# A change to a kernel

A Trainium2 kernel in raw Bass. Each change is traced through the code before it is run; then its result is given, and at the end why.

## The inputs

From the reference program:

~~~python
D_MODEL = 1024
BATCH = 1
SEQ = 512
DEPTH = 1
HG_HEADS = 4
HG_KDIM = 128
HG_VDIM = 128
HG_WIDTH = HG_HEADS * HG_KDIM
HG_CHUNK = 64
ATT_GROUPS = ((128, 1), (512, 4), (2048, 16))
ATT_HEADS_PER_GROUP = 4
ATT_HEAD_DIM = 128
N_ATT_HEADS = ATT_HEADS_PER_GROUP * len(ATT_GROUPS)
ATT_QKV_WIDTH = N_ATT_HEADS * ATT_HEAD_DIM
ATT_WIDTH = ATT_HEADS_PER_GROUP * ATT_HEAD_DIM
ATT_BLOCK = 128
ALIBI_MAX = 8.0
COL_WIDTHS = (HG_WIDTH, HG_WIDTH, HG_HEADS * HG_VDIM, HG_HEADS * HG_VDIM,
              ATT_QKV_WIDTH, ATT_QKV_WIDTH, ATT_QKV_WIDTH, D_MODEL, D_MODEL)
IN_COLS = sum(COL_WIDTHS)
D_FF = 2816
CONV_W = 3
N_MOD = 6
EPS = 1e-6
kernel_name = "hybrid_hgrn2_dilated_attn_convffn_adaln"
_drawn_inputs = setup_inputs
def setup_inputs(seed: int = 0) -> dict:
    key = jax.random.key(seed)
    ks = jax.random.split(key, 18)
    nrm = jax.random.normal
    f32 = jnp.float32
    D = D_MODEL
    return {
        "x": nrm(ks[0], (BATCH, SEQ, D), f32),
        "c": nrm(ks[1], (BATCH, D), f32),
        "w_ada": nrm(ks[2], (DEPTH, D, N_MOD * D), f32) * (0.5 * D ** -0.5),
        "b_ada": nrm(ks[3], (DEPTH, N_MOD * D), f32) * 0.01,
        "g_norm_mix": 1.0 + 0.02 * nrm(ks[4], (DEPTH, D), f32),
        "w_in": nrm(ks[5], (DEPTH, D, IN_COLS), f32) * D ** -0.5,
        "lb_logits": 0.1 * nrm(ks[6], (DEPTH + 1, HG_WIDTH), f32),
        "g_hg_norm": 1.0 + 0.02 * nrm(ks[7], (DEPTH, HG_HEADS, HG_VDIM), f32),
        "w_branch_a": nrm(ks[8], (DEPTH, HG_HEADS * HG_VDIM, D), f32) * (HG_HEADS * HG_VDIM) ** -0.5,
        "w_branch_b": nrm(ks[9], (DEPTH, ATT_WIDTH, D), f32) * ATT_WIDTH ** -0.5,
        "w_out": nrm(ks[10], (DEPTH, D, D), f32) * D ** -0.5,
        "g_norm_ffn": 1.0 + 0.02 * nrm(ks[11], (DEPTH, D), f32),
        "w_up": nrm(ks[12], (DEPTH, D, 2 * D_FF), f32) * D ** -0.5,
        "conv_w": nrm(ks[13], (DEPTH, CONV_W, D_FF), f32) * CONV_W ** -0.5,
        "conv_b": 0.01 * nrm(ks[14], (DEPTH, D_FF), f32),
        "w_down": nrm(ks[15], (DEPTH, D_FF, D), f32) * D_FF ** -0.5,
        "g_final": 1.0 + 0.02 * nrm(ks[16], (D,), f32),
    }
def setup_inputs(seed=0):
    import zlib
    import numpy as np
    out = dict(_drawn_inputs(seed))
    spreads = {}
    factors = {'b_ada': 3.143,
     'g_norm_mix': 4.412,
     'lb_logits': 8.0,
     'g_hg_norm': 7.074,
     'g_norm_ffn': 13.767,
     'conv_b': 39.059,
     'g_final': 8.287}
    for name, (base, spread) in spreads.items():
        noise = np.random.default_rng([zlib.crc32(name.encode()), seed]).standard_normal(out[name].shape)
        drawn = base * np.exp(spread * noise) if base else spread * noise
        out[name] = __import__('jax').numpy.asarray(drawn.astype(out[name].dtype))
    for name, factor in factors.items():
        out[name] = (out[name] * factor).astype(out[name].dtype)
    return out
~~~

## The kernel

This version passes the check below. Parts that the changes do not touch are left out, as marked.

~~~python
from contextlib import ExitStack
import numpy as np
import concourse.bass as bass
from concourse import mybir
F32 = mybir.dt.float32
F32R = mybir.dt.float32r
I8 = mybir.dt.int8
ALU = mybir.AluOpType
ACT = mybir.ActivationFunctionType
AX_X = mybir.AxisListType.X
P = 128
D = 1024
S = 512
KT = D // P
TT = S // P
# ... lines 16 to 24 left out
FT = D_FF // P
# ... lines 26 to 33 left out
U_GA = U_HG + 2
U_GB = U_GA + 4
U_A = U_GB + 4
U_B = U_A + 2
U_OUT = U_B + 2
U_UP = U_OUT + 4
U_DOWN = U_UP + FT
STEPS = FT // 2
# ... lines 42 to 44 left out
SLOTS = 6
# ... lines 46 to 54 left out
SLOT_HVT = 6
SLOT_KDT, SLOT_UPD, SLOT_O, SLOT_SS = 13, 14, 15, 16
# ... lines 57 to 62 stand in the diff
for _u in range(MOD_SLOT, MOD_SLOT + 11):
    _n = MOD_FIRST + sum(len(v) for v in MOD_UNITS.values())
# ... lines 65 to 71 left out
def plan_banks():
    uses, table, turn = [0] * 8, {}, {"gemm": 0, "small": 0, "rows": 0, "start": 0, "mod1": 0, "fourth": 0, "zero": 0, "one": 0, "turn": 0, "out": 0}
    def use(name, pool):
# ... lines 75 to 78 left out
        turn[pool] += 1
        table[name] = (b, uses[b])
# ... lines 81 to 94 stand in the diff
            for t in range(TT):
                use(("out", (u - U_OUT) // 2, t), "out")
        for name in small_products(u):
            use(name, "small")
    for half in range(2):
# ... lines 100 to 153 left out
BANKS = plan_banks()
# ... lines 155 to 162 left out
def layer_kernel(nc, x, c, w_ada, b_ada, g_norm_mix, w_in, lb_logits, g_hg_norm, w_branch_a, w_branch_b, w_out,
                 g_norm_ffn, w_up, conv_w, conv_b, w_down, g_final, out):
    with ExitStack() as ctx:
        BASE = 16512
        def at(name, kb, shape, dt=F32):
            return nc.alloc_sbuf_tensor_at(name, shape, dt, offset=BASE + int(kb * KB))
# ... lines 169 to 182 stand in the diff
        hq = at("hq", 0, [P, HEADS, S])
        hk = at("hk", 8, [P, HEADS, S])
# ... lines 185 to 214 left out
        gates_dram = nc.dram_tensor("gates", (2 * KT, P), F32, kind="Internal").ap()
# ... lines 216 to 257 left out
        def small(name, cols, rows=P, dt=F32):
# ... lines 259 to 263 left out
        ones = small("ones", P)
# ... lines 265 to 274 left out
        mod = small("mod", 48)
        csig = small("csig", 8)
        csilu = small("csilu", 8)
        lbd = small("lbd", 4)
        lb = small("lb", 4)
        oml = small("oml", 4)
        a1 = small("a1", 8)
# ... lines 282 to 288 left out
        rstd = small("rstd", 12)
# ... lines 290 to 297 left out
        bank = [ctx.enter_context(nc.psum_tensor(f"bank{i}", [P, 512], F32)) for i in range(8)]
        def sem(name):
            return ctx.enter_context(nc.semaphore(name))
        full = [sem(f"bank_full{b}") for b in range(8)]
        free = [sem(f"bank_free{b}") for b in range(8)]
# ... lines 303 to 309 stand in the diff
        mix2hi_done, mix2lo_done = sem("mix2hi_done"), sem("mix2lo_done")
        dn_diff, dnhi_done, dnlo_done, dn_used = (
# ... lines 312 to 315 left out
        x_in_s = [sem(f"x_landed{t}") for t in range(TT)]
        x_again = sem("x_again")
        c_in, vec_in = sem("c_in"), sem("vec_in")
        landings = [sem(f"landings{i}") for i in range(2 * (KT // 2))]
        pair_done = sem("ada_pair_summed")
# ... lines 321 to 331 left out
        csig_done, lbd_done = sem("csig_done"), sem("lbd_done")
        lb_done = sem("lb_done")
        sq_done = sem("sq_done")
        rstd_done = sem("rstd_done")
        xn_done = [sem("xn_act"), sem("xn_dve")]
        xn2_done = [sem(f"xn_ffn_tile{t}") for t in range(TT)]
        h2_tmp_done, h2_hi_done = sem("h2_tmp_done"), sem("h2_hi_done")
        h2_lo_done = [[sem(f"h2_lo_{eng}_half{half}") for eng in ("dve", "pool")] for half in range(2)]
        h_hi_done = sem("h_hi_done")
        h_lo_done = [sem(f"h_lo{k}") for k in range(KT)]
# ... lines 342 to 344 left out
        h_tmp_done = sem("h_tmp_done")
# ... lines 346 to 365 left out
        def claim(eng, name):
            b, n = BANKS[name]
            if n:
                eng.wait_ge(free[b], n)
            return bank[b]
        def filled(ins, name):
            ins.then_inc(full[BANKS[name][0]], 1)
        def ready(eng, name):
            b, n = BANKS[name]
            eng.wait_ge(full[b], n + 1)
            return bank[b]
        def release(ins, name):
            ins.then_inc(free[BANKS[name][0]], 1)
        def evacuated(eng, name):
            b, n = BANKS[name]
            eng.wait_ge(free[b], n + 1)
        def up_over(eng, name, i=STEPS - 1):
# ... lines 383 to 398 stand in the diff
        def h2_part(half, k):
            return h_tmp2[k // 2 % 2][:, k % 2, HALF[half]]
# ... lines 401 to 404 left out
        def h2_low_wait(eng, half, k):
            eng.wait_ge(h2_lo_done[half][h2_low_engine(half, k)], h2_low_count(half, k))
# ... lines 407 to 411 left out
        def cols_of(w, c0):
            return w[0][:, bass.ds(c0, 256)].rearrange("(k p) c -> p k c", p=P)
        def unit_source(u):
            if u < U_PAIR:
                return cols_of(w_in, 256 * u)
            if u < U_HG:
                p, what = divmod(u - U_PAIR, 3)
                return cols_of(w_in, (C_AQ, C_AK, C_AV)[what] + 256 * p)
            if u < U_GA:
                return cols_of(w_in, C_HG + 256 * (u - U_HG))
            if u < U_A:
                return cols_of(w_in, C_GATES + 256 * (u - U_GA))
            if u < U_OUT:
                w, j = (w_branch_a, u - U_A) if u < U_B else (w_branch_b, u - U_B)
                return w[0][:, 512 * j:512 * j + 512].rearrange("(k p) c -> p k c", p=P)
            c, kh = divmod(u - U_OUT, 2)
            return w_out[0][512 * kh:512 * kh + 512, 512 * c:512 * c + 512].rearrange("(k p) c -> p k c", p=P)
# ... lines 429 to 432 left out
        def _(sp):
            def load_unit(u, src, slot):
                sp.wait_ge(hi_done, u - 1)
                sp.wait_ge(lo_done, u - 1)
                width = src.shape[2]
                sp.dma_start(raw[slot][:, :].rearrange("p (k c) -> p k c", c=width), src).then_inc(raw_in[slot], 16)
            def gate_row(w):
                src = gates_dram[KT * w:KT * (w + 1), :].rearrange("(a k) p -> a (k p)", a=1)
                sp.dma_start((g1_row, g2_row)[w][:, :], src.broadcast_to([P, D])).then_inc(gate_in[w], 16)
            def group_rows(h):
                sp.dma_start(wg[h % 2][:, :, :], wg_dram[h:h + 1].broadcast_to([P, NG, S])).then_inc(wg_in[h % 2], 16)
# ... lines 444 to 472 stand in the diff
                    sp.dma_start(gates_dram, gates[:, :]).then_inc(gates_out, 16)
# ... lines 474 to 493 left out
                for n in MOD_UNITS.get(u - 1, ()):
                    if n >= MOD_FIRST + 2:
                        sp.wait_ge(part_done, n - MOD_FIRST - 1)
                    sp.dma_start(ada2[n % 2][:, :, :], cols_of(w_ada, 256 * n)).then_inc(ada2_in[n % 2], 16)
            def down_rows(i):
                return w_down[0][bass.ds(i * 256, 256), :].rearrange("(k p) c -> p k c", p=P)
            def load_down(i):
                sp.dma_start(dn_raw[:, :].rearrange("p (k c) -> p k c", k=2), down_rows(i)).then_inc(landings[SLOTS], 16)
# ... lines 502 to 549 left out
        def _(pool):
            n_chain = [0]
            def link(ins):
                n_chain[0] += 1
                ins.then_inc(pchain, 1)
                pool.wait_ge(pchain, n_chain[0])
# ... lines 556 to 577 left out
            def build_masks(levels):
                for j in levels:
                    half = 1 << j
                    nb = P // (2 * half)
                    for a in range(2):
                        m = masks[:, j, a, :].rearrange("p (blk tok) -> p blk tok", blk=nb)
                        link(pool.memset(masks[:, j, a, :], 1.0))
                        select(m, [[-2 * half, nb], [0, half]], -half * a, 1)
                        ins = pool.affine_select(out=m, in_=m, compare_op=ALU.is_ge, fill=0.0, base=half * a + half - 1,
                                                 pattern=[[2 * half, nb], [0, half]], channel_multiplier=-1)
                    ins.then_inc(masks_done, 1)
            def low_h(k):
                pool.wait_ge(h_hi_done, k + 1)
                whole_h(pool, k)
                pool.tensor_tensor(h_lo[:, k, :], h_part(k), h_hi[:, k, :].bitcast(F32),
                                   ALU.subtract).then_inc(h_lo_done[k], 1)
# ... lines 594 to 601 left out
            def low_part(u, slot):
                pool.wait_ge(hi_done, u + 1)
                for i in range(4):
                    cols = slice(512 * i, 512 * i + 512)
                    ins = pool.tensor_tensor(wlo[slot][:, cols], raw[slot][:, cols], whi[slot][:, cols].bitcast(F32),
                                             ALU.subtract)
                ins.then_inc(lo_done, 1)
            pool.wait_ge(sq_done, TT)
# ... lines 610 to 631 stand in the diff
                low_part(2 * i + 6, 0)
                low_part(2 * i + 7, 1)
            low_part(U_UP, 0)
# ... lines 635 to 662 left out
            def last_root(t):
                col = slice(2 * TT + t, 2 * TT + t + 1)
                first, last = sorted((0, 1), key=lambda half: rows_after(t, half))
                pool.wait_ge(sq_done, TT + rows_after(t, first))
                link(pool.tensor_scalar(ssq[:, col], ssp[:, 2 * t + first:2 * t + first + 1], 1.0, EPS, ALU.mult, ALU.add))
                pool.wait_ge(sq_done, TT + rows_after(t, last))
                link(pool.tensor_tensor(ssq[:, col], ssq[:, col], ssp[:, 2 * t + last:2 * t + last + 1], ALU.add))
                pool.tensor_tensor(rstd[:, col], ssq[:, col], mhalf[:, 0:1], ALU.pow).then_inc(root_last, 1)
# ... lines 671 to 681 left out
        def _(act):
            def high_part(slot, landed):
                act.wait_ge(raw_in[slot], landed - 16)
                act.activation(whi[slot][:, :], raw[slot][:, :], ACT.Copy).then_inc(hi_done, 1)
            def unit_high(u):
                if u >= U_OUT + 2:
# ... lines 688 to 690 left out
                    else:
# ... lines 692 to 699 stand in the diff
            rows(vec_rows, B_ADA, b_ada.rearrange("l (k p) -> (l k) p", p=P), 48)
            rows(vec_rows, G_MIX, g_norm_mix.rearrange("l (k p) -> (l k) p", p=P), 8)
            rows(vec_rows, G_FFN, g_norm_ffn.rearrange("l (k p) -> (l k) p", p=P), 8)
            rows(vec_rows, G_HG, g_hg_norm.rearrange("l h p -> (l h) p"), 4)
            rows(vec_rows, LB, lb_logits.rearrange("l (k p) -> (l k) p", p=P), 8)
            rows(conv_rows, 0, conv_w.rearrange("l j (k p) -> (l j k) p", p=P), 66)
            rows(conv_rows, 66, conv_b.rearrange("l (k p) -> (l k) p", p=P), 22)
            b = ready(act, "cT")
            act.activation(csig[:, :], b[:, 0:KT], ACT.Sigmoid).then_inc(csig_done, 1)
# ... lines 709 to 732 stand in the diff
            evacuated(act, "cT")
            for t in range(TT):
# ... lines 735 to 753 stand in the diff
                        b = ready(act, ("hvT", t))
                        release(act.activation(hv[:, t, :], b[:, :], ACT.Copy), ("hvT", t))
# ... lines 756 to 766 left out
                if u == SLOT_O + 1:
                    for h in range(HEADS):
                        b = ready(act, ("o", h))
                        src, dst = (a.rearrange("p (pr two tok) -> p pr two tok", two=2, tok=P)
# ... lines 771 to 780 left out
                if u == SLOT_SS + 2:
                    for h in range(HEADS):
                        evacuated(act, ("ss", h))
                        act.activation(o_rs[:, h, :], o_rs[:, h, :], ACT.Exp, scale=-0.5).then_inc(rs_done, 1)
# ... lines 785 to 915 left out
            def xn_again(t, cols):
                act.wait_ge(rstd_done, 2 + t)
                act.activation(xn_ffn[:, t, cols], x1[:, t, cols], ACT.Copy,
                               scale=rstd[:, TT + t:TT + t + 1]).then_inc(xn2_done[t], 1)
            def high_pair(half, j):
                k = 2 * j
                act.wait_ge(h2_tmp_done, half * KT // 2 + j + 1)
                act.activation(h_hi[:, k, HALF[half]], h2_part(half, k), ACT.Copy).then_inc(h2_hi_done, 1)
# ... lines 924 to 927 left out
                release(act.activation(h2_part(half, k), b[:, 256:512], ACT.Identity, scale=a2[:, k:k + 1],
                                       bias=mod[:, 24 + k:25 + k]), ("xT2", half, j))
# ... lines 930 to 936 stand in the diff
            high_part(1, 8 * (U_UP + 2))
            for j in range(KT // 2):
                high_pair(1, j)
            CW = convc[:, :]
            def first_tap(i):
                for t in range(2):
                    bk, n = BANKS[f"gate{t}"]
                    act.wait_ge(full[bk], i + (n + 1))
                    act.activation(gated_up[:, t, :], bank[bk][:, :], ACT.Identity,
                                   scale=CW[:, bass.ds(2 * i + (2 * FT + t), 1)],
                                   bias=CW[:, bass.ds(2 * i + (3 * FT + t), 1)]).then_inc(conv0_done, 1)
# ... lines 948 to 1011 left out
            def square(t, half):
                act.wait_ge(x2_done, rows_after(t, half))
                cols = slice(512 * half, 512 * half + 512)
                act.activation(x2_squares[:, t, cols], x1[:, t, cols], ACT.Square, scale=D ** -0.5,
                               accum_out=ssp[:, 2 * t + half:2 * t + half + 1]).then_inc(sq_done, 1)
# ... lines 1017 to 1026 left out
        def _(pe):
            def mm(o, lhsT, rhs, start=True, stop=True, **kw):
                return pe.matmul(o, lhsT, rhs, start=start, stop=stop, **kw)
# ... lines 1030 to 1035 left out
            def vector_rows():
# ... lines 1037 to 1039 left out
                filled(transpose(b[:, N_VEC:N_VEC + 88], conv_rows[:, :]), "vec")
            def modulation(b, col, n, sums):
                pe.wait_ge(part_done, n - MOD_FIRST + 1)
                for t in range(2):
# ... lines 1044 to 1060 stand in the diff
            def unit_parts(u, slot, width):
                pe.wait_ge(lo_done, u + 1)
                return [w[slot][:, :].rearrange("p (k c) -> p k c", c=width) for w in (whi, wlo)]
# ... lines 1064 to 1078 left out
            def turned(half):
                for j in range(KT // 2):
                    b = claim(pe, ("xT2", half, j))
                    for i in range(4):
                        k, t = 2 * j + i // 2, 2 * half + i % 2
                        if j == 0 and i < 2:
                            pe.wait_ge(xn2_done[t], 1)
# ... lines 1086 to 1092 stand in the diff
                kts = KT if u < U_A else HEADS
                pe.wait_ge(hi_done, u + 1)
# ... lines 1095 to 1108 left out
                pe.wait_ge(lo_done, u + 1)
# ... lines 1110 to 1113 left out
            def out_products(u):
                c, kh = divmod(u - U_OUT, 2)
                parts = unit_parts(u, u % 2, 512)
# ... lines 1117 to 1129 left out
            def products(u):
                if u >= U_OUT:
                    return out_products(u)
                hT = (h_hi, h_lo)
                n = tiles_of(u)
                width = 512 if U_A <= u < U_OUT else 256
                if u < U_OUT:
# ... lines 1137 to 1143 stand in the diff
                    b = claim(pe, ("g", u, t))
                    if u >= U_A:
                        ins = feature_tile(b[:, :], parts, t * P, (ya_hi, ya_lo) if u < U_B else (yb_hi, yb_lo), HEADS)
                    elif n == 4:
# ... lines 1148 to 1164 left out
            def small(u):
# ... lines 1166 to 1222 left out
                for p in range(PAIRS):
# ... lines 1224 to 1248 left out
                    if u == s + 2:
# ... lines 1250 to 1255 left out
                        for hh in range(2):
# ... lines 1257 to 1260 left out
                            for n, (q, k) in enumerate(blocks):
                                first = n == 0 or blocks[n - 1][0] != q
                                last = n == len(blocks) - 1 or blocks[n + 1][0] != q
# ... lines 1264 to 1273 left out
                if u in (SLOT_STAT, SLOT_STAT + 1):
                    name, src = (("mT", nmax), ("sT", ssum))[u - SLOT_STAT]
# ... lines 1276 to 1281 left out
                if u == SLOT_GATES:
                    pe.wait_ge(gp_done, 1)
                    b = claim(pe, "gates")
                    filled(transpose(b[0:2 * KT, 0:P], gp[:, :]), "gates")
                if u - 1 in MOD_UNITS:
                    b = claim(pe, ("mod2", u - 1))
# ... lines 1288 to 1339 stand in the diff
                return [BANKS[f"{name}{t}"] for t in range(2)]
            def up_step(bks, parts, k, cols, last):
                for t, (bk, _) in enumerate(bks):
                    ins = three_passes(bank[bk][:, cols], [a[:, k, t * P:(t + 1) * P] for a in parts],
# ... lines 1344 to 1346 left out
            def up_tiles(name, half, i):
                parts = unit_parts(2 * i + U_UP + half, half, 256)
# ... lines 1349 to 1352 left out
            def first_values():
                hi, lo = (w[1][:, :].rearrange("p (k c) -> p k c", c=256) for w in (whi, wlo))
                pe.wait_ge(hi_done, U_UP + 2)
                for bk, n in two_banks("val"):
                    pe.wait_ge(free[bk], n)
                for k in range(KT):
                    for t, (bk, _) in enumerate(two_banks("val")):
                        for a in (h_hi, h_lo):
                            mm(bank[bk][:, :], hi[:, k, t * P:(t + 1) * P], a[:, k, :], k == 0 and a is h_hi, False,
                               skip_group_check=True)
                pe.wait_ge(lo_done, U_UP + 2)
# ... lines 1364 to 1440 left out
        def _(dve):
            n_chain = [0]
            def link(ins):
                n_chain[0] += 1
                ins.then_inc(dchain, 1)
                dve.wait_ge(dchain, n_chain[0])
            tt, ts, stt = dve.tensor_tensor, dve.tensor_scalar, dve.scalar_tensor_tensor
# ... lines 1448 to 1452 left out
            def partial_sums(unit, sums):
                for k in range(KT):
                    dst = sums if k % 2 == 0 else unit[:, 1, :]
# ... lines 1456 to 1459 left out
                    else:
                        ins = ts(dst, unit[:, k, :], sc, None, ALU.mult)
                    ins.then_inc(part_chain[k % 2], 1)
                    n_part[k % 2] += 1
# ... lines 1464 to 1491 stand in the diff
                link(tt(b[:, 2:4], b[:, 2:4], vec[:, G_MIX + 2 * j:G_MIX + 2 * j + 2], ALU.mult))
                tt(a1[:, cols], b[:, 2:4], weighted_bias[:, cols], ALU.add).then_inc(mod1_done, 1)
                release(tt(mod[:, cols], b[:, 0:2], vec[:, B_ADA + 2 * j:B_ADA + 2 * j + 2], ALU.add), ("mod1", j))
            def low_h(k):
                dve.wait_ge(h_hi_done, k + 1)
                whole_h(dve, k)
                tt(h_lo[:, k, :], h_part(k), h_hi[:, k, :].bitcast(F32), ALU.subtract).then_inc(h_lo_done[k], 1)
# ... lines 1499 to 1504 left out
            release(dve.tensor_copy(convc[:, :], b[:, N_VEC:N_VEC + 88]), "vec")
# ... lines 1506 to 1523 stand in the diff
                b = ready(dve, ("xT2", half, k // 2))
                if k >= 4:
                    h2_low_wait(dve, half, k - 4)
                ts(h2_part(half, k), b[:, 0:256], a2[:, k:k + 1], mod[:, 24 + k:25 + k], ALU.mult, ALU.add).then_inc(h2_tmp_done, 1)
            def small_results(u):
                if u == SLOT_DIAG:
                    for h in range(HEADS):
                        dve.wait_ge(f_done, h + 1)
                        q, kk, dst = (a[:, h, :].rearrange("p (pr two tok) -> p pr two tok", two=2, tok=P)
                                      for a in (hq, hk, qk))
                        tt(dst[:, :, 0, :], q[:, :, 0, :], kk[:, :, 0, :], ALU.mult)
                        tt(dst[:, :, 1, ::-1], q[:, :, 1, :], kk[:, :, 1, :], ALU.mult).then_inc(qk_done, 1)
# ... lines 1536 to 1542 left out
                if u - 2 in MOD_UNITS:
# ... lines 1544 to 1550 left out
                    tt(mod[:, cols], mod[:, cols], vec[:, cols], ALU.add).then_inc(mod2_done, 1)
# ... lines 1552 to 1883 left out
            CW = convc[:, :]
            def taps(i):
                for t in range(2):
# ... lines 1887 to 1889 left out
                    stt(tt_, bank[bk][:, 0:S - 1], CW[:, bass.ds(2 * i + (FT + t), 1)], tt_, ALU.mult,
                        ALU.add).then_inc(tap_done, 1)
                    dve.wait_ge(tap_done, 2 * i + t + 1)
                    tt_ = gated_up[:, t, 2:S]
# ... lines 1894 to 1900 stand in the diff
                for t in range(2):
                    bk, n = BANKS[f"val{t}"]
                    dve.wait_ge(full[bk], i + (n + 1))
                    dve.wait_ge(gelu_done, 2 * i + t + 1)
                    tt(gated_up[:, t, :], gated_up[:, t, :], bank[bk][:, :], ALU.mult).then_inc(free[bk], 1)
# ... lines 1906 to 1909 left out
            def mixes(i):
# ... lines 1911 to 1913 left out
                def one(tile):
# ... lines 1915 to 1919 left out
                tt(one(mix2[1]), e1, e0, ALU.subtract).then_inc(mix_done, 1)
# ... lines 1921 to 1929 left out
            def slot_sum(n):
                s_ = sl_raw[n % SLOTS]
                dve.wait_ge(landings[n % SLOTS], landed(n))
# ... lines 1933 to 2034 left out
def kernel(**inputs):
# ... lines 2036 to 2039 left out
    for name in _INS:
        a = np.ascontiguousarray(inputs[name])
        arrays[f"in_{name}_dram"] = a
        args.append(nc.dram_tensor(f"in_{name}_dram", a.shape, mybir.dt.from_np(a.dtype), kind="ExternalInput").ap())
    shape, dtype = _OUT
    args.append(nc.dram_tensor("out_dram", shape, mybir.dt.from_np(np.dtype(dtype)), kind="ExternalOutput").ap())
# ... lines 2046 to 2048 left out
~~~

## The check

Each version is built for the chip and then run in the instruction-level simulator with its race detector on. The run must end, and the outputs must be finite and agree with the reference within bounds. A version can fail by a data race, a semaphore race, a deadlock, NaN or inf, wrong values, a read of memory that it has not written, or a refusal by the build. The simulator fills memory that was never written with NaN and refuses most reads of bytes that still belong to an earlier tile.

## Change 1, to the kernel above

~~~diff
--- before.py
+++ after.py
@@ -57,6 +57,7 @@
 SLOT_STAT = U_PAIR + 3 * PAIRS + 2
 SLOT_BC = SLOT_STAT + 3
 MOD_FIRST = 8
+GROWN = 3
 OUT_HALVES = ((2, 0), (2, 1), (3, 0), (3, 1))
 MOD_SLOT, MOD_TWICE = 17, (19, 20, 22, 23, 26)
 MOD_UNITS = {}
@@ -81,14 +82,14 @@
         uses[b] += 1
     use("cT", "mod1")
     use("vec", "rows")
-    for k, pool in enumerate(("start", "start", "zero", "one", "fourth", "rows", "start", "start")):
+    for k, pool in enumerate(("start", "start", "zero", "one", "rows", "fourth", "zero", "one")):
         use(("xT", 0, k), pool)
     for j in range(KT // 2):
         use(("mod1", j), "mod1")
-    for u, t, pool in ((0, 0, "gemm"), (0, 1, "gemm"), (1, 0, "gemm"), (1, 1, "fourth")):
+    for u, t, pool in ((0, 0, "rows"), (0, 1, "fourth"), (1, 0, "zero"), (1, 1, "one"), (2, 0, "start"), (2, 1, "start")):
         use(("g", u, t), pool)
     for u in range(U_UP):
-        if u >= 2:
+        if u >= GROWN:
             for t in range(tiles_of(u)):
                 use(("g", u, t), "gemm")
         if u >= U_OUT and (u - U_OUT) % 2 == 0:
@@ -169,14 +170,16 @@
         raw = [at(f"w_raw{i}", 120 + 8 * i, [P, 2048]) for i in range(2)]
         whi = [at(f"w_hi{i}", 136 + 8 * i, [P, 2048], F32R) for i in range(2)]
         wlo = [at(f"w_lo{i}", 152 + 8 * i, [P, 2048], F32R) for i in range(2)]
-        raw.append(at("w_raw_2", 48, [P, 2048]))
-        whi.append(at("w_hi_2", 64, [P, 2048], F32R))
-        wlo.append(at("w_lo_2", 72, [P, 2048], F32R))
+        raw += [at("w_raw_2", 108, [P, 2048]), at("w_raw_3", 48, [P, 2048])]
+        whi += [at("w_hi_2", 24, [P, 2048], F32R), at("w_hi_3", 64, [P, 2048], F32R)]
+        wlo += [at("w_lo_2", 108, [P, 2048], F32R), at("w_lo_3", 72, [P, 2048], F32R)]
+        def slot_of(u):
+            return u if u <= GROWN else u % 2
         h_hi = at("h_hi", 168, [P, KT, S], F32R)
         h_lo = at("h_lo", 184, [P, KT, S], F32R)
         x_in = at("x_in", 0, [P, TT, D])
         xn_in = at("xn_in", 16, [P, TT, D])
-        x_turned = at("x_turned", 0, [P, 4, S])
+        x_turned = at("x_turned", 0, [P, 6, S])
         ada = [at(f"ada{j}", 32 + 16 * j, [P, KT, 512]) for j in range(KT // 2)]
         part = at("part", 96, [P, 2, 512])
         h_tmp = at("h_tmp", 100, [P, 4, S])
@@ -303,7 +306,7 @@
         raw_in = [sem(f"raw_in{i}") for i in range(2)]
         hi_done = sem("hi_done")
         share_in = [sem(f"share_in{j}") for j in range(KT // 2)]
-        hi_share, lo_share = sem("hi_share"), sem("lo_share")
+        hi_share, lo_share, early_share = sem("hi_share"), sem("lo_share"), sem("early_share")
         lo_done = sem("lo_done")
         own_hi_done, own_lo_done = sem("own_hi_done"), sem("own_lo_done")
         mix_done, mixhi_done, mixlo_done = sem("mix_done"), sem("mixhi_done"), sem("mixlo_done")
@@ -383,16 +386,37 @@
             b, n = BANKS[f"{name}1"]
             eng.wait_ge(full[b], i + (n + 1))
         def landed(n):
-            return 32 + sum(32 if m < STEPS else 16 for m in range(n % SLOTS, n + 1, SLOTS))
+            return 64 + sum(32 if m < STEPS else 16 for m in range(n % SLOTS, n + 1, SLOTS))
         def products_of(n):
             return SECOND[0] if n < STEPS else SECOND[1]
         def rows_after(t, half):
             return LAST_ORDER.index((t, half)) + 1
         def whole_h(eng, k):
-            if 2 <= k < 6:
+            if k >= 2:
                 eng.wait_ge(h_tmp_done, k - 1)
             else:
                 evacuated(eng, ("xT", 0, k))
+        def quarter_in(eng, j, k):
+            eng.wait_ge(landings[(4 * j + k // 2) % 8], 16 * 2 * (j // 2 + 1))
+        def share_landed(eng, j, u):
+            if u < 2:
+                eng.wait_ge(share_in[j], 16 * 2)
+            elif j < KT // 2 - 1:
+                eng.wait_ge(x_in_s[j], 16 * 2)
+            else:
+                eng.wait_ge(raw_in[0], 16)
+        def share_high(eng, j, u):
+            if (j, u) == (0, 1):
+                eng.wait_ge(early_share, 1)
+            elif j < KT // 2 - 1:
+                eng.wait_ge(hi_share, GROWN * j + u + (j + u == 0))
+            else:
+                eng.wait_ge(hi_done, u + 1)
+        def share_low(eng, j, u):
+            if j < KT // 2 - 1:
+                eng.wait_ge(lo_share, GROWN * j + u + 1)
+            else:
+                eng.wait_ge(lo_done, u + 1)
         def h_part(k):
             return h_tmp[:, k % 4, :]
         HALF = [slice(0, S // 2), slice(S // 2, S)]
@@ -444,29 +468,28 @@
             sp.dma_start(c_rows[:, :], c.rearrange("b (k p) -> (b k) p", p=P)).then_inc(c_in, 16)
             for t in range(TT):
                 sp.dma_start(x_in[:, t, :], x_tok[:, t, :]).then_inc(x_in_s[t], 16)
-            def ada_half(j, half):
-                ks = slice(4 * half, 4 * half + 4)
-                for i in range(2):
-                    sp.dma_start(ada[j][:, ks, 256 * i:256 * i + 256],
-                                 cols_of(w_ada, D * i + 256 * j)[:, ks, :]).then_inc(landings[2 * j + half], 16)
+            def ada_quarters(j):
+                if j >= 2:
+                    sp.wait_ge(pair_done, j - 1)
+                if j == 2:
+                    ready(sp, ("mod1", 0))
+                for q in range(4):
+                    ks, got = slice(2 * q, 2 * q + 2), landings[(4 * j + q) % 8]
+                    for i in range(2):
+                        sp.dma_start(ada[j][:, ks, 256 * i:256 * i + 256],
+                                     cols_of(w_ada, D * i + 256 * j)[:, ks, :]).then_inc(got, 16)
             def first_shares(j):
-                for u in range(2):
+                third = x_in_s[j] if j < KT // 2 - 1 else raw_in[0]
+                for u in range(GROWN):
                     sp.dma_start(raw[u][:, 512 * j:512 * j + 512].rearrange("p (k c) -> p k c", c=256),
-                                 unit_source(u)[:, 2 * j:2 * j + 2, :]).then_inc(share_in[j], 16)
-            for half in range(2):
-                ada_half(0, half)
-            first_shares(0)
-            for half in range(2):
-                ada_half(1, half)
-            for j in range(2, KT // 2):
-                ada_half(j, 0)
-                first_shares(j - 1)
-                ada_half(j, 1)
-            first_shares(KT // 2 - 1)
+                                 unit_source(u)[:, 2 * j:2 * j + 2, :]).then_inc(third if u == 2 else share_in[j], 16)
+            for j in range(KT // 2):
+                ada_quarters(j)
+                first_shares(j)
             ready(sp, ("mod1", 1))
-            sp.dma_start(raw[2][:, :].rearrange("p (k c) -> p k c", c=256), unit_source(2)).then_inc(raw_in[0], 16)
+            sp.dma_start(raw[GROWN][:, :].rearrange("p (k c) -> p k c", c=256), unit_source(GROWN)).then_inc(raw_in[1], 16)
             for u in range(U_UP):
-                if u >= 3:
+                if u > GROWN:
                     load_unit(u, unit_source(u), u % 2)
                 if u == SLOT_GATES + 4:
                     evacuated(sp, "gates")
@@ -610,22 +633,21 @@
             inverse_root(0, TT)
             def low_share(j, u):
                 cols = slice(512 * j, 512 * j + 512)
-                if j < KT // 2 - 1:
-                    pool.wait_ge(hi_share, 2 * j + u + 1)
-                else:
-                    pool.wait_ge(hi_done, u + 1)
+                share_high(pool, j, u)
                 pool.tensor_tensor(wlo[u][:, cols], raw[u][:, cols], whi[u][:, cols].bitcast(F32),
                                    ALU.subtract).then_inc(lo_share if j < KT // 2 - 1 else lo_done, 1)
             for j in range(KT // 2):
                 low_share(j, 0)
                 low_share(j, 1)
-                if 0 < j < KT // 2 - 1:
-                    low_h(2 * j)
+                if j == 0:
+                    low_h(0)
                 if j < KT // 2 - 1:
                     low_h(2 * j + 1)
-            low_part(2, 2)
+                low_share(j, 2)
+            low_part(GROWN, GROWN)
             build_distances()
-            for u, levels in ((3, (0,)), (4, (1, 2)), (5, (3, 4, 5, 6))):
+            build_masks((0,))
+            for u, levels in ((4, (1, 2)), (5, (3, 4, 5, 6))):
                 low_part(u, u % 2)
                 build_masks(levels)
             with pool.Fori(0, U_UP // 2 - 3) as i:
@@ -692,8 +714,8 @@
                         act.wait_ge(out_used, c + 1)
                 elif u > 2:
                     ready(act, ("g", u - 2, tiles_of(u - 2) - 1))
-                    if u == 3:
-                        act.wait_ge(hi_done, 3)
+                    if u == GROWN + 1:
+                        act.wait_ge(hi_done, GROWN + 1)
                 high_part(u % 2, 16 * (u // 2 + 1))
             def rows(dst, r0, src, n):
                 act.dma_start(dst[r0:r0 + n, :], src).then_inc(vec_in, 16)
@@ -709,24 +731,26 @@
             def first_h(j):
                 act.wait_ge(mod1_done, j + 1)
                 evacuated(act, ("mod1", j))
+                def scaled(k, dst):
+                    src = x_turned[:, k - 2, :] if k >= 2 else ready(act, ("xT", 0, k))[:, :]
+                    return act.activation(dst, src, ACT.Identity, scale=a1[:, k:k + 1], bias=mod[:, k:k + 1])
+                for k in (2 * j, 2 * j + 1):
+                    if k >= 2:
+                        evacuated(act, ("xT", 0, k))
+                    scaled(k, h_hi[:, k, :]).then_inc(h_hi_done, 1)
                 for k in (2 * j, 2 * j + 1):
                     if k >= 4:
                         act.wait_ge(h_lo_done[k - 4], 1)
-                    src = x_turned[:, k - 2, :] if 2 <= k < 6 else ready(act, ("xT", 0, k))[:, :]
-                    if 2 <= k < 6:
-                        evacuated(act, ("xT", 0, k))
-                    def scaled(dst):
-                        return act.activation(dst, src, ACT.Identity, scale=a1[:, k:k + 1], bias=mod[:, k:k + 1])
-                    scaled(h_hi[:, k, :]).then_inc(h_hi_done, 1)
-                    if 2 <= k < 6:
-                        scaled(h_part(k)).then_inc(h_tmp_done, 1)
+                    if k >= 2:
+                        scaled(k, h_part(k)).then_inc(h_tmp_done, 1)
                     else:
-                        release(scaled(h_part(k)), ("xT", 0, k))
+                        release(scaled(k, h_part(k)), ("xT", 0, k))
             def kept_x(k):
                 b = ready(act, ("xT", 0, k))
                 release(act.activation(x_turned[:, k - 2, :], b[:, :], ACT.Copy), ("xT", 0, k))
             def high_share(j, u):
                 cols = slice(512 * j, 512 * j + 512)
+                share_landed(act, j, u)
                 act.activation(whi[u][:, cols], raw[u][:, cols],
                                ACT.Copy).then_inc(hi_share if j < KT // 2 - 1 else hi_done, 1)
             act.wait_ge(consts, 1)
@@ -735,19 +759,21 @@
                 act.wait_ge(x_in_s[t], 16)
                 act.activation(squares[:, t, :], x_in[:, t, :], ACT.Square, accum_out=ssq[:, t:t + 1]).then_inc(sq_done, 1)
             act.wait_ge(rstd_done, 1)
-            for t in range(TT - 1):
+            for t in range(2):
                 act.activation(xn_in[:, t, :], x_in[:, t, :], ACT.Copy, scale=rstd[:, t:t + 1]).then_inc(xn_done[0], 1)
-            for j in range(KT // 2):
-                act.wait_ge(share_in[j], 16 * 2)
-                high_share(j, 0)
-                high_share(j, 1)
-                if j == 0:
-                    for k in range(2, 6):
-                        kept_x(k)
+            kept_x(2)
+            kept_x(3)
+            high_share(0, 0)
+            kept_x(4)
+            first_h(0)
+            ready(act, ("xT", 0, KT - 1))
+            high_share(0, 2)
+            act.wait_ge(lbd_done, 1)
+            act.activation(lb[:, :], lbd[:, :], ACT.Sigmoid).then_inc(lb_done, 1)
+            for j in range(1, KT // 2):
+                for u in range(GROWN):
+                    high_share(j, u)
                 first_h(j)
-                if j == 0:
-                    act.wait_ge(lbd_done, 1)
-                    act.activation(lb[:, :], lbd[:, :], ACT.Sigmoid).then_inc(lb_done, 1)
             def small_results(u):
                 if u in (SLOT_HVT + 1, SLOT_HVT + 2):
                     for t in range(2 * (u - SLOT_HVT) - 2, 2 * (u - SLOT_HVT)):
@@ -930,7 +956,7 @@
                 evacuated(act, ("xT2", half, j))
                 act.activation(h_hi[:, k, HALF[half]], h2_part(half, k), ACT.Copy).then_inc(h2_hi_done, 1)
             for u in range(U_UP):
-                if u >= 2:
+                if u >= GROWN:
                     unit_high(u + 1)
                 small_results(u)
                 evacuate(u)
@@ -1044,17 +1070,24 @@
                     cols = slice((col + t) * P, (col + t + 1) * P)
                     ins = transpose(b[:, cols], sums[:, t * P:(t + 1) * P])
                 return ins
+            def direct_sums():
+                b = claim(pe, ("mod1", 0))
+                for k in (KT - 2, KT - 1):
+                    quarter_in(pe, 0, k)
+                    for t in range(4):
+                        mm(b[:, t:t + 1], ada[0][:, k, t * P:(t + 1) * P], csilu[:, k:k + 1], k == KT - 2, False,
+                           skip_group_check=True)
             def first_modulation(j):
                 b = claim(pe, ("mod1", j))
                 pe.wait_ge(pair_done, j + 1)
                 for t in range(4):
-                    ins = mm(b[:, t:t + 1], part[:, j % 2, t * P:(t + 1) * P], ones[:, 0:1])
+                    ins = mm(b[:, t:t + 1], part[:, j % 2, t * P:(t + 1) * P], ones[:, 0:1], j > 0, True, skip_group_check=True)
                 filled(ins, ("mod1", j))
             def transposed_x(k):
                 b = claim(pe, ("xT", 0, k))
                 if k == 0:
-                    pe.wait_ge(xn_done[0], TT - 1)
-                    pe.wait_ge(xn_done[1], 1)
+                    pe.wait_ge(xn_done[0], 2)
+                    pe.wait_ge(xn_done[1], 2)
                 for t in range(TT):
                     ins = transpose(b[:, t * P:(t + 1) * P], xn_in[:, t, k * P:(k + 1) * P])
                 filled(ins, ("xT", 0, k))
@@ -1086,7 +1119,7 @@
                         ins = transpose(b[:, i * P:(i + 1) * P], xn_ffn[:, t, k * P:(k + 1) * P])
                     filled(ins, ("xT2", half, j))
             def first_two_tiles(u, width):
-                slot = 2 if u == 2 else u % 2
+                slot = slot_of(u)
                 hi, lo = (w[slot][:, :].rearrange("p (k c) -> p k c", c=width) for w in (whi, wlo))
                 tokens_out = tiles_of(u) == 4 and u < U_A
                 a_hi, a_lo = (h_hi, h_lo) if u < U_A else (ya_hi, ya_lo) if u < U_B else (yb_hi, yb_lo)
@@ -1137,7 +1170,7 @@
                     first_two_tiles(u, width)
                     if n == 2:
                         return
-                parts = unit_parts(u, 2 if u == 2 else u % 2, width)
+                parts = unit_parts(u, slot_of(u), width)
                 for t in range(n):
                     if u < U_OUT and t < 2:
                         continue
@@ -1288,52 +1321,55 @@
                     for i, n in enumerate(MOD_UNITS[u - 1]):
                         ins = modulation(b, 2 * i, n, part2[n % 4])
                     filled(ins, ("mod2", u - 1))
-            def growing_products(j, u):
-                if j < KT // 2 - 1:
-                    pe.wait_ge(lo_share, 2 * j + u + 1)
+            def grown(j, u, w, a, first=False, last=False):
+                w = w[u][:, :].rearrange("p (k c) -> p k c", c=256)
+                for k in (2 * j, 2 * j + 1):
+                    if a is h_hi:
+                        pe.wait_ge(h_hi_done, k + 1)
+                    else:
+                        pe.wait_ge(h_lo_done[k], 1)
+                    for t in range(2):
+                        o = claim(pe, ("g", u, t)) if first and k == 0 else bank[BANKS["g", u, t][0]]
+                        ins = mm(o[:, :], w[:, k, t * P:(t + 1) * P], a[:, k, :], first and k == 0, last and k == KT - 1,
+                                 skip_group_check=True)
+                        if last and k == KT - 1:
+                            filled(ins, ("g", u, t))
+            def growing_products(j):
+                for u in range(2):
+                    share_high(pe, j, u)
+                    grown(j, u, whi, h_hi, first=True)
+                    share_low(pe, j, u)
+                    grown(j, u, wlo, h_hi)
+                for u in range(2):
+                    grown(j, u, whi, h_lo, last=True)
+                share_high(pe, j, 2)
+                grown(j, 2, whi, h_hi, first=True)
+                if j:
+                    if j < KT // 2 - 1:
+                        first_modulation(j + 1)
+                    grown(j, 2, whi, h_lo)
                 else:
-                    pe.wait_ge(lo_done, u + 1)
-                parts = [w[u][:, :].rearrange("p (k c) -> p k c", c=256) for w in (whi, wlo)]
-                if j == 0:
-                    for t in range(2):
-                        claim(pe, ("g", u, t))
-                def both_tiles(k, w, a, stop):
-                    for t in range(2):
-                        o = bank[BANKS["g", u, t][0]]
-                        ins = mm(o[:, :], w[:, k, t * P:(t + 1) * P], a[:, k, :], k == 0 and w is parts[0] and a is h_hi, stop,
-                                 skip_group_check=True)
-                        if stop:
-                            filled(ins, ("g", u, t))
-                for k in (2 * j, 2 * j + 1):
-                    pe.wait_ge(h_hi_done, k + 1)
-                    both_tiles(k, parts[0], h_hi, False)
-                    both_tiles(k, parts[1], h_hi, False)
-                for k in (2 * j, 2 * j + 1):
-                    pe.wait_ge(h_lo_done[k], 1)
-                    both_tiles(k, parts[0], h_lo, k == KT - 1)
+                    grown(j, 2, whi, h_lo)
+                    first_modulation(1)
+                share_low(pe, j, 2)
+                grown(j, 2, wlo, h_hi, last=True)
             def unread_turns(name, n):
                 b = claim(pe, name)
                 for i in range(n):
                     transpose(b[:, 0:P], ident[:, :])
             vector_rows()
-            unread_turns(("xT", 0, 2), 26)
-            for k in range(6):
+            unread_turns(("xT", 0, 2), 20)
+            for k in range(4):
                 transposed_x(k)
+            direct_sums()
+            transposed_x(4)
             first_modulation(0)
-            unread_turns(("g", 0, 0), 6)
-            growing_products(0, 0)
-            for k in (6, 7):
+            for k in range(5, KT):
                 transposed_x(k)
-            growing_products(0, 1)
-            first_modulation(1)
-            growing_products(1, 0)
-            for j in range(2, KT // 2):
-                first_modulation(j)
-                growing_products(j - 1, 1)
-                growing_products(j, 0)
-            growing_products(KT // 2 - 1, 1)
+            for j in range(KT // 2):
+                growing_products(j)
             for u in range(U_UP):
-                if u >= 2:
+                if u >= GROWN:
                     products(u)
                 small(u)
             def two_banks(name):
@@ -1464,28 +1500,24 @@
                 for i in range(2):
                     dve.wait_ge(part_chain[i], n_part[i])
                 tt(sums, sums, unit[:, 1, :], ALU.add).then_inc(part_done, 1)
-            def pair_sums(j):
+            def pair_sums(j, ks):
                 acc = bank[6][:, :]
-                if j:
-                    dve.wait_ge(pair_done, j)
-                if j == 1:
-                    modulated(0)
-                if j >= 2:
-                    ready(dve, ("mod1", j - 2))
-                for k in range(KT):
-                    if k % 4 == 0:
-                        dve.wait_ge(landings[2 * j + k // 4], 16 * 2)
+                last = KT - 3 if j == 0 else KT - 1
+                for k in ks:
+                    if j and k == 0:
+                        dve.wait_ge(pair_done, j)
+                    if k % 2 == 0:
+                        quarter_in(dve, j, k)
                     sc = csilu[:, k:k + 1]
                     if k == 0:
                         link(ts(acc, ada[j][:, k, :], sc, None, ALU.mult))
-                    elif k < KT - 1:
+                    elif k < last:
                         link(stt(acc, ada[j][:, k, :], sc, acc, ALU.mult, ALU.add))
                     else:
                         stt(part[:, j % 2, :], ada[j][:, k, :], sc, acc, ALU.mult, ALU.add).then_inc(pair_done, 1)
-                    if j > 1 and k == 1:
-                        modulated(j - 1)
-                    if j == 1 and k == 1:
-                        low_h(0)
+            def kept_x(k):
+                b = ready(dve, ("xT", 0, k))
+                release(dve.tensor_copy(x_turned[:, k - 2, :], b[:, :]), ("xT", 0, k))
             def modulated(j):
                 b = ready(dve, ("mod1", j))
                 cols = slice(2 * j, 2 * j + 2)
@@ -1506,18 +1538,29 @@
             link(stt(weighted_bias[:, :], vec[:, B_ADA + KT:B_ADA + 2 * KT], 1.0, vec[:, G_MIX:G_MIX + KT], ALU.add,
                      ALU.mult))
             tt(lbd[:, :], vec[:, LB:LB + 4], vec[:, LB + 4:LB + 8], ALU.subtract).then_inc(lbd_done, 1)
+            pair_sums(0, range(2))
             dve.wait_ge(rstd_done, 1)
-            t = TT - 1
-            dve.wait_ge(x_in_s[t], 16)
-            ts(xn_in[:, t, :], x_in[:, t, :], rstd[:, t:t + 1], None, ALU.mult).then_inc(xn_done[1], 1)
-            for j in range(KT // 2):
-                pair_sums(j)
-            modulated(KT // 2 - 1)
+            for t in (2, 3):
+                dve.wait_ge(x_in_s[t], 16)
+                ts(xn_in[:, t, :], x_in[:, t, :], rstd[:, t:t + 1], None, ALU.mult).then_inc(xn_done[1], 1)
+            pair_sums(0, range(2, KT - 2))
+            share_landed(dve, 0, 1)
+            dve.tensor_copy(whi[1][:, 0:512], raw[1][:, 0:512]).then_inc(early_share, 1)
+            modulated(0)
+            for k in (5, 6, 7):
+                kept_x(k)
+            pair_sums(1, range(KT))
+            modulated(1)
+            for j in range(2, KT // 2):
+                pair_sums(j, range(3))
+                low_h(2 * j - 2)
+                pair_sums(j, range(3, KT))
+                modulated(j)
             for k in (KT - 2, KT - 1):
                 low_h(k)
             ready(dve, ("mod1", 2))
-            dve.wait_ge(raw_in[0], 16)
-            dve.tensor_copy(whi[2][:, :], raw[2][:, :]).then_inc(hi_done, 1)
+            dve.wait_ge(raw_in[1], 16)
+            dve.tensor_copy(whi[GROWN][:, :], raw[GROWN][:, :]).then_inc(hi_done, 1)
             dve.wait_ge(lb_done, 1)
             link(ts(oml[:, :], lb[:, :], -1.0, 1.0, ALU.mult, ALU.add))
             def make_h2(half, k):
@@ -1894,7 +1937,7 @@
                     stt(tt_, bank[bk][:, 0:S - 2], CW[:, bass.ds(2 * i + t, 1)], tt_, ALU.mult,
                         ALU.add).then_inc(free[bk], 1)
             def down_differences(i):
-                dve.wait_ge(landings[SLOTS], 16 * (i + 1) + 32)
+                dve.wait_ge(landings[SLOTS], 16 * (i + 1) + 64)
                 blocks = dn_raw[:, :].rearrange("p (b c) -> p b c", b=4)
                 tt(blocks[:, 1:3, :], blocks[:, 1:3, :], blocks[:, ::-3, :], ALU.subtract).then_inc(dn_diff, 1)
             def gate_times_value(i):
~~~

### Trace

1. Hunks in order.
- `GROWN = 3`: units 0 to 2 grow by shares.
- Bank plan: `xT` 4 to 7 move to rows, fourth, zero, one. `g` 0 to 2 take rows, fourth, zero, one, start, start.
- SBUF: `w_raw_2` and `w_lo_2` both at 108, `w_hi_2` at 24, slot 3 at 48/64/72, `x_turned` grows to 6 rows.
- New semaphore `early_share`; `landed` bases go from 32 to 64.
- New waits `whole_h`, `quarter_in`, `share_landed`, `share_high`, `share_low`.
- SP: quarter loads on `landings[(4 * j + q) % 8]`; third shares on `x_in_s[j]` or `raw_in[0]`.
- Pool, ACT and DVE: reordered shares, `kept_x`, `low_h`. PE: `direct_sums`, a split `first_modulation`, `grown`.

2. SBUF overlaps. `x_turned` spans 0 to 12 KiB, over `x_in` rows 0 to 2. Each `kept_x` waits for an `xT` fill, and PE waited for `xn_done[0]` at 2 and `xn_done[1]` at 2 before the first transpose, so every `x_in` reader is done. `w_hi_2` (24 to 32) covers `xn_in` rows 2 and 3; ACT's `ready(act, ("xT", 0, KT - 1))` precedes `high_share(0, 2)`, which closes it. `w_lo_2` is an in-place subtraction over `w_raw_2`, element on the same element. `w_raw_3` covers `ada[1]`; `ready(sp, ("mod1", 1))` follows `pair_done` 2. `w_hi_3` and `w_lo_3` cover `ada[2]`; DVE's `ready(dve, ("mod1", 2))` precedes the copy into `whi[GROWN]`, and `low_part` waits on that copy. Other tenants of 108 to 116 are in omitted lines.

3. Does anything deadlock? SP stops at j=2 for `pair_done` 1 and the fill of `mod1` 0. `pair_done` 1 needs quarters 0 to 2 of `ada[0]` and the fill of `mod1` 0 needs quarters 0 to 3, all already issued. PE reaches `first_modulation(0)` after `xT` 4, whose rows bank DVE frees early through `vec`. DVE then reaches `modulated(0)`, ACT `first_h(0)`, and PE transposes 5 to 7 into fourth, zero and one, freed by the kept copies. `xT` 5 to 7 are copied by DVE before `pair_sums(1, ...)`. In j=0 PE runs `first_modulation(1)` after `h_lo` 0 and 1, both made by Pool. `h_lo` producers are Pool 0, 1, 3, 5 and DVE 2, 4, 6, 7, all eight once. No cycle appears.

4. Share counts. ACT gives `hi_share` for (0,0), (0,2), (1,0)...; the formula gives 1, 2, 3, 4, 5, 6, 7, 8, 9. `early_share` covers (0,1). Pool's `lo_share` order gives 3j+u+1. For j=3 `hi_done` goes 1, 2, 3; DVE's increment to 4 follows `low_h(7)`, which waits for `h_hi_done` 8, issued by ACT after all three. These counts agree.

5. Reuse of `landings`. The j=0 quarters put two increments of 16 on `landings[0..3]`, waited at 32; j=2 adds 32 more, waited at 64. `sp.wait_ge(pair_done, j - 1)` orders DVE's waits before that, and `ready(sp, ("mod1", 0))` orders PE's wait on quarter 3. For j=3, `pair_done` 2 covers all of j=1. The semaphore is safe here, by explicit waits.

6. Is the reuse of `x_in_s` guarded the same way? The `x_in` load does `.then_inc(x_in_s[t], 16)`. ACT waits `act.wait_ge(x_in_s[t], 16)` before its squares. SP then runs `ada_quarters(0)`, whose `if j >= 2` skips every wait, and `first_shares(0)`, whose u=2 load also does `then_inc(third, 16)` with `third = x_in_s[0]`. `ada_quarters(1)` again has no wait, and `first_shares(1)` adds 16 to `x_in_s[1]`. No SP line waits for ACT's reads of `x_in_s[0]` or `x_in_s[1]` first.

7. So both DMAs may be in flight while ACT waits for 16. Each posts per-engine increments, and the Trainium skill's page "DMA: Bandwidth & Descriptors" says completion on one issuing engine is not FIFO, and that two in-flight DMAs sharing a semaphore can satisfy a wait before the earlier one landed. ACT's 16 on `x_in_s[0]` can be met by the share's increments. For j=2, `pair_done` 1 and `mod1` 0 come after the DVE and ACT waits on `x_in_s[2]`, so that index is ordered; `x_in_s[3]` gets no share. Indices 0 and 1 remain a semaphore race.

8. PSUM flags in `direct_sums`. For k=6 each of t=0..3 runs with start True on column t of one bank. The Trainium skill's page "PSUM — Partial Sum Buffer" says that such a matmul clears the written bits of the whole 2 KiB bank on its quadrants. After t=3 only column 3 has its bit. For k=7, start False, columns 0, 1 and 2 overwrite, losing the k=6 part; column 3 adds. `first_modulation(0)` then adds with start False onto all four. Shift tiles 0 and 1 and scale tile 0 therefore each lack one eighth of their sum. `skip_group_check=True` silences the group check only. This is a second fault, wrong values.

9. `grown` is different: t=0 and t=1 use separate banks, so `first and k == 0` starts one group per bank, and k=1 accumulates properly. `pair_sums` still owns bank 6; its pool membership is in omitted lines. PE's read of `csilu` follows `xn_done[1]`, raised by DVE after `pair_sums(0, range(2))` used `csilu`.

10. Ranking. Step 7's race concerns the first waits of the run and would be reported while it runs. Step 8's lost partial sums show only when the outputs are compared, and they also depend on the bounds. The forecast is a semaphore race on `x_in_s[0]` or `x_in_s[1]`, with wrong values as the next most likely result.

Verdict before the run: it fails with a semaphore race (chance of passing: 9 in 100).

### Result

The version failed with a semaphore race.

~~~text
SemaphoreRace: SP (I-216) increments semaphore 143:x_landed0 from 16 to 32 and is not ordered after Activation (I-844)'s wait for it >= 16, which can be met by SP (I-202) (incremented it to 16) and also by this update: on hardware the wait may pass after either.
~~~

## Trying a fix

Steps 6 and 7 found it: semaphore 143, `x_landed0`; I-202 is the `x_in` load, I-216 the third share, I-844 ACT's wait for 16. `x_in_s[1]` has the same slip. SP must see 16 before adding the third share. Step 8's start flags are mended too.

~~~diff
--- before.py
+++ after.py
@@ -482,4 +482,6 @@
                 third = x_in_s[j] if j < KT // 2 - 1 else raw_in[0]
                 for u in range(GROWN):
+                    if u == 2 and j < KT // 2 - 1:
+                        sp.wait_ge(x_in_s[j], 16)
                     sp.dma_start(raw[u][:, 512 * j:512 * j + 512].rearrange("p (k c) -> p k c", c=256),
                                  unit_source(u)[:, 2 * j:2 * j + 2, :]).then_inc(third if u == 2 else share_in[j], 16)
@@ -1076,5 +1078,5 @@
                     quarter_in(pe, 0, k)
                     for t in range(4):
-                        mm(b[:, t:t + 1], ada[0][:, k, t * P:(t + 1) * P], csilu[:, k:k + 1], k == KT - 2, False,
+                        mm(b[:, t:t + 1], ada[0][:, k, t * P:(t + 1) * P], csilu[:, k:k + 1], k == KT - 2 and t == 0, False,
                            skip_group_check=True)
             def first_modulation(j):
~~~

The share's increment now comes after the 16 that ACT's and DVE's waits count, so it cannot stand in for them. SP waits only for loads it has already issued, so no cycle arises. In `direct_sums` one start clears the bank, columns 1 to 3 overwrite on clear bits, and k=7 adds. The main risk left is an overlap at 108 to 116 or 24 to 32 with a tenant in left-out lines. Chance of passing: 77 in 100.

The patched version passed the check.

The run confirms that both hunks together pass the check; the start-flag hunk was not tested alone, and the patched version was not run on a chip. The SP wait cures the race for indices 0 and 1. At j=2 it adds an order that `pair_done` and `mod1` 0 already give. The patch gives up SP's freedom to issue the first two third shares, and the loads behind them, before the x row has landed.

## Why change 1 failed

The deciding rule: an increment that a wait did not count, but that could help to meet it in place of a counted one, is safe only when it is ordered after that wait or after the increments that the wait counted. It is a rule of the race check; the message names the missing order after the wait, and the Trainium skill's page "DMA: Bandwidth & Descriptors" gives the chip's side of it. Before the change, the printed lines gave each `x_in_s[t]` only its x load at this stage, and the shares counted on `share_in[j]`, so no second load could meet the wait. A chip could square x rows not yet landed; that harm is not run.

Step 8's fault has its own rule, from the page that step 8 cites: groups open at once in one bank and quadrant may have at most one start, on the first matmul issued there. Before the change each column of `first_modulation` took a single matmul, so a later start cleared only bits that no addition still needed.

The trace in hindsight. The forecast was right. Steps 6 and 7 decided it: no SP wait stands between the two increments of `x_in_s[0]`.

Step 4 is false in "1, 2, 3, 4, 5, 6, 7, 8, 9": `hi_share` gets 8 increments, two at j=0 and three each at j=1 and j=2, and the formula ends at 3*2+2 = 8. Its conclusion that the counts agree holds. Step 1 is also wrong to list `whole_h` among the new waits: it was there before, and only its condition changed, from `2 <= k < 6` to `k >= 2`.

Step 10 is wrong to call these "the first waits of the run": ACT waits for `cT` and `consts` before its first wait on `x_in_s[0]`. The forecast does not depend on it.

Step 3's bank freeing and step 9's "separate banks" rest on the left-out pool table. The printed plan shows no use of the pool `fourth` before `xT` 5, so by those lines no kept copy had to free that bank.

Step 8's second fault follows from the PSUM page; its effect was not run, because the race was reported first and the patched version mends both together.

To carry over. When a change gives an existing DMA semaphore a load that some wait on it does not count, check that the load's increment is ordered after that wait or after the increments that the wait counts; issue order on one queue does not supply that order.
